# Start-up rework: finer input and weight loads, pinned scale and split order, deferred parameter and state loads, first sum of squares moved to GpSimd

A Trainium2 kernel in Tile, reviewed for correctness before it was run.

## The reference

~~~python
import jax, jax.numpy as jnp
from jax import lax
import numpy as np
D_MODEL = 2048
BATCH = 1
SEQ = 256
DEPTH = 2
DEC_BATCH = 8
DEC_SEQ = 4
PAST_LEN = 2048
PAGE_SIZE = 128
N_META = 16
D_A = D_MODEL // 2
D_B = D_MODEL // 2
K_A = 31
K_B = 3
D_IN_EVEN = 2 * D_A + 3 * D_B
POOL_WINDOWS = (2, 4, 8, 16)
N_POOL_GROUPS = 4
D_POOL = D_MODEL // N_POOL_GROUPS
POOL_BUF = 15
D_FF = 4 * D_MODEL
N_EVEN = (DEPTH + 1) // 2
N_ODD = DEPTH // 2
EPS = 1e-6
kernel_name = "hybrid_conv_pool_decoder_step"
def rmsnorm(x, g):
    xf = x.astype(jnp.float32)
    y = xf * lax.rsqrt(jnp.mean(xf * xf, axis=-1, keepdims=True) + EPS)
    return (y * g.astype(jnp.float32)).astype(x.dtype)
def layernorm(x, g, b):
    xf = x.astype(jnp.float32)
    mu = jnp.mean(xf, axis=-1, keepdims=True)
    xc = xf - mu
    y = xc * lax.rsqrt(jnp.mean(xc * xc, axis=-1, keepdims=True) + EPS)
    return (y * g.astype(jnp.float32) + b.astype(jnp.float32)).astype(x.dtype)
def causal_dwconv(x_ext, w):
    c = x_ext.shape[-1]
    return lax.conv_general_dilated(
        x_ext, w[:, None, :].astype(x_ext.dtype), window_strides=(1,), padding='VALID',
        dimension_numbers=('NWC', 'WIO', 'NWC'), feature_group_count=c)
def even_mixer(h, buf_a, buf_b, w_in, conv_a_w, conv_a_b, ln_g, ln_b, conv_b_w, w_out):
    proj = jnp.einsum('nld,de->nle', h, w_in)
    a_val, a_gate, b_gate, c_gate, b_x = jnp.split(
        proj, [D_A, 2 * D_A, 2 * D_A + D_B, 2 * D_A + 2 * D_B], axis=-1)
    a = a_val * jax.nn.sigmoid(a_gate)
    a_ext = jnp.concatenate([buf_a, a], axis=1)
    a_conv = causal_dwconv(a_ext, conv_a_w) + conv_a_b.astype(a.dtype)
    a_out = jax.nn.silu(layernorm(a_conv, ln_g, ln_b))
    v = c_gate * b_x
    v_ext = jnp.concatenate([buf_b, v], axis=1)
    b_out = b_gate * causal_dwconv(v_ext, conv_b_w)
    y = jnp.einsum('nle,ed->nld', jnp.concatenate([a_out, b_out], axis=-1), w_out)
    return y, a_ext[:, -(K_A - 1):], v_ext[:, -(K_B - 1):]
def pool_mixer(h, buf, pos, w_groups, scale):
    l = h.shape[1]
    u_ext = jnp.concatenate([buf, h], axis=1)
    cs = jnp.cumsum(u_ext.astype(jnp.float32), axis=1)
    cs = jnp.pad(cs, ((0, 0), (1, 0), (0, 0)))
    end = cs[:, POOL_BUF + 1:]
    hf = h.astype(jnp.float32)
    outs = []
    for g, w in enumerate(POOL_WINDOWS):
        sl = slice(g * D_POOL, (g + 1) * D_POOL)
        start = cs[:, POOL_BUF + 1 - w:POOL_BUF + 1 - w + l, sl]
        cnt = jnp.minimum(pos + 1, w).astype(jnp.float32)[None, :, None]
        pooled = (end[..., sl] - start) / cnt - hf[..., sl]
        outs.append(jnp.einsum('nlc,cd->nld', pooled, w_groups[g].astype(jnp.float32)))
    y = jnp.concatenate(outs, axis=-1) * scale.astype(jnp.float32)
    return y.astype(h.dtype), u_ext[:, -POOL_BUF:]
def squared_relu_mlp(h, w_up, w_down):
    return jnp.einsum('nlf,fd->nld', jnp.square(jax.nn.relu(jnp.einsum('nld,df->nlf', h, w_up))), w_down)
def trunk(x, pos, bufs_a, bufs_b, bufs_p, norm_mix, norm_mlp, norm_final, w_in_even,
          conv_a_w, conv_a_b, ln_a_g, ln_a_b, conv_b_w, w_out_even, pool_w, pool_scale,
          w_mlp_up, w_mlp_down):
    new_a, new_b, new_p = [], [], []
    for layer in range(DEPTH):
        h = rmsnorm(x, norm_mix[layer])
        if layer % 2 == 0:
            e = layer // 2
            y, na, nb = even_mixer(h, bufs_a[e], bufs_b[e], w_in_even[e], conv_a_w[e], conv_a_b[e],
                                   ln_a_g[e], ln_a_b[e], conv_b_w[e], w_out_even[e])
            new_a.append(na)
            new_b.append(nb)
        else:
            o = layer // 2
            y, npool = pool_mixer(h, bufs_p[o], pos, pool_w[o], pool_scale[o])
            new_p.append(npool)
        x = x + y
        x = x + squared_relu_mlp(rmsnorm(x, norm_mlp[layer]), w_mlp_up[layer], w_mlp_down[layer])
    x = rmsnorm(x, norm_final)
    return x, jnp.stack(new_a), jnp.stack(new_b), jnp.stack(new_p)
def setup_inputs(seed: int = 0) -> dict:
    key = jax.random.key(seed)
    ks = jax.random.split(key, 20)
    def nrm(k, shape, scale):
        return jax.random.normal(k, shape, jnp.float32) * scale
    return {
        "x_prompt": nrm(ks[0], (BATCH, SEQ, D_MODEL), 1.0),
        "x_sample": nrm(ks[1], (DEC_BATCH, DEC_SEQ, D_MODEL), 1.0),
        "state_conv_a": nrm(ks[2], (N_EVEN, DEC_BATCH, K_A - 1, D_A), 0.5),
        "state_conv_b": nrm(ks[3], (N_EVEN, DEC_BATCH, K_B - 1, D_B), 0.5),
        "state_pool": nrm(ks[4], (N_ODD, DEC_BATCH, POOL_BUF, D_MODEL), 1.0),
        "meta_tokens": nrm(ks[5], (N_META, D_MODEL), 1.0),
        "norm_mix": 1.0 + nrm(ks[6], (DEPTH, D_MODEL), 0.02),
        "norm_mlp": 1.0 + nrm(ks[7], (DEPTH, D_MODEL), 0.02),
        "norm_final": 1.0 + nrm(ks[8], (D_MODEL,), 0.02),
        "w_in_even": nrm(ks[9], (N_EVEN, D_MODEL, D_IN_EVEN), D_MODEL ** -0.5),
        "conv_a_w": nrm(ks[10], (N_EVEN, K_A, D_A), K_A ** -0.5),
        "conv_a_b": nrm(ks[11], (N_EVEN, D_A), 0.02),
        "ln_a_g": 1.0 + nrm(ks[12], (N_EVEN, D_A), 0.02),
        "ln_a_b": nrm(ks[13], (N_EVEN, D_A), 0.02),
        "conv_b_w": nrm(ks[14], (N_EVEN, K_B, D_B), K_B ** -0.5),
        "w_out_even": nrm(ks[15], (N_EVEN, D_A + D_B, D_MODEL), (D_A + D_B) ** -0.5),
        "pool_w": nrm(ks[16], (N_ODD, N_POOL_GROUPS, D_POOL, D_POOL), D_POOL ** -0.5),
        "pool_scale": 1.0 + nrm(ks[17], (N_ODD, D_MODEL), 0.02),
        "w_mlp_up": nrm(ks[18], (DEPTH, D_MODEL, D_FF), D_MODEL ** -0.5),
        "w_mlp_down": nrm(ks[19], (DEPTH, D_FF, D_MODEL), D_FF ** -0.5),
    }
def reference(x_prompt, x_sample, state_conv_a, state_conv_b, state_pool, meta_tokens,
              norm_mix, norm_mlp, norm_final, w_in_even, conv_a_w, conv_a_b, ln_a_g, ln_a_b,
              conv_b_w, w_out_even, pool_w, pool_scale, w_mlp_up, w_mlp_down):
    params = (norm_mix, norm_mlp, norm_final, w_in_even, conv_a_w, conv_a_b, ln_a_g, ln_a_b,
              conv_b_w, w_out_even, pool_w, pool_scale, w_mlp_up, w_mlp_down)
    dt = x_prompt.dtype
    meta = jnp.broadcast_to(meta_tokens.astype(dt)[None], (BATCH, N_META, D_MODEL))
    xp = jnp.concatenate([meta, x_prompt], axis=1)
    pos_p = jnp.arange(N_META + SEQ, dtype=jnp.int32)
    zeros_a = [jnp.zeros((BATCH, K_A - 1, D_A), dt) for _ in range(N_EVEN)]
    zeros_b = [jnp.zeros((BATCH, K_B - 1, D_B), dt) for _ in range(N_EVEN)]
    zeros_p = [jnp.zeros((BATCH, POOL_BUF, D_MODEL), dt) for _ in range(N_ODD)]
    yp, new_conv_a_prompt, new_conv_b_prompt, new_pool_prompt = trunk(
        xp, pos_p, zeros_a, zeros_b, zeros_p, *params)
    y_prompt = yp[:, N_META:]
    pos_s = PAST_LEN + jnp.arange(DEC_SEQ, dtype=jnp.int32)
    bufs_a = [state_conv_a[e] for e in range(N_EVEN)]
    bufs_b = [state_conv_b[e] for e in range(N_EVEN)]
    bufs_p = [state_pool[o] for o in range(N_ODD)]
    y_sample, new_conv_a_sample, new_conv_b_sample, new_pool_sample = trunk(
        x_sample, pos_s, bufs_a, bufs_b, bufs_p, *params)
    return (y_prompt, y_sample, new_conv_a_prompt, new_conv_b_prompt, new_pool_prompt,
            new_conv_a_sample, new_conv_b_sample, new_pool_sample)
_drawn_inputs = setup_inputs
def setup_inputs(seed=0):
    import zlib
    import numpy as np
    out = dict(_drawn_inputs(seed))
    spreads = {}
    factors = {'norm_mlp': 2.711,
     'norm_final': 2.865,
     'conv_a_b': 3.691,
     'ln_a_g': 6.508,
     'ln_a_b': 7.031,
     'pool_scale': 6.081}
    for name, (base, spread) in spreads.items():
        noise = np.random.default_rng([zlib.crc32(name.encode()), seed]).standard_normal(out[name].shape)
        drawn = base * np.exp(spread * noise) if base else spread * noise
        out[name] = __import__('jax').numpy.asarray(drawn.astype(out[name].dtype))
    for name, factor in factors.items():
        out[name] = (out[name] * factor).astype(out[name].dtype)
    return out
~~~

## The kernel before

This version passed the check below.

~~~python
from contextlib import ExitStack
import numpy as np
import concourse.bacc as bacc
import concourse.bass as bass
import concourse.tile as tile
from concourse import mybir
from concourse.bass_utils import run_bass_kernel_spmd
from concourse.masks import make_identity
F32 = mybir.dt.float32
F32R = mybir.dt.float32r
AF = mybir.ActivationFunctionType
ALU = mybir.AluOpType
P = 128
D = 2048
NK = D // P
DFF = 4 * D
NMETA, SEQ, NB, NS = 16, 256, 8, 4
TP = NMETA + SEQ
T = TP + NB * NS
TE = T + NB * NS
T1 = T - NMETA
KA, KB = 31, 3
EA = KA - 1 + NS
EB = KB - 1 + NS
XA = KA - 1 + TP
XB = KB - 1 + TP
NI = 8
PB = 15
EP = PB + NS
NBLK = 4
CT, HT, WB = 16, 8, 5
WARM = 24
NI_AT = (52, 60)
LN_AT = (56, 84, 92)
NM_AT = ((60, 66), (96, 104))
NP_AT = (12, 16)
EPS = 1e-6
def grouped(ks, ms, first):
    ks, ms = list(ks), list(ms)
    order = [(k, m) for k in ks for m in ms[:first]]
    return order + [(k, m) for m in ms[first:] for k in ks]
def in_proj_columns():
    a = [[i, NI + i] for i in range(NI)]
    b = [[2 * NI + i, 3 * NI + i, 4 * NI + i] for i in range(NI)]
    order = a[0] + a[1]
    for i in range(NI):
        order += (a[i + 2] if i + 2 < NI else []) + b[i]
    return order
IN_ORDER = grouped(range(NK), in_proj_columns(), 4)
OUT_B_ORDER = grouped(range(NI, NK), range(NK), 6)
OUT_A_ORDER = grouped(range(NI), range(NK), 6)
OUT_ORDER = OUT_B_ORDER + OUT_A_ORDER
GROUPS = (3, 2, 1, 0)
POOL_ORDER = [
    (g, k, m) for g in GROUPS for k, m in grouped(range(4), range(4), 4 if g == GROUPS[0] else 0)
]
CHANNELS = [tuple(range(NK)), [4 * g + k for g in GROUPS for k in range(4)]]
def up_order(layer, j):
    return grouped(CHANNELS[layer], range(j * CT, (j + 1) * CT), UP_FIRST[layer] if j == 0 else 0)
def down_order(layer, j):
    return grouped(range(j * CT, (j + 1) * CT), CHANNELS[1 - layer], 4)
UP_FIRST = (4, 7)
UP_ORDER, DOWN_ORDER = (
    [[x for j in range(NBLK) for x in order(layer, j)] for layer in range(2)]
    for order in (up_order, down_order)
)
C_NMIX, C_NMLP, C_NFIN = 0, 2 * NK, 4 * NK
C_CAB = 5 * NK
C_LNG, C_LNB = C_CAB + NI, C_CAB + 2 * NI
C_PSC = C_LNB + NI
C_CBW = C_PSC + NK
C_CAW = C_CBW + NI * KB
NPAR = C_CAW + NI * KA
def view(ap, dims, offset=0):
    return bass.AP(ap.tensor, ap.offset + offset, [list(ap.ap[0])] + dims)
def trunk(
    tc, xT, par, sa, sb, sp, w_in, w_out, w_pool, w_up, w_down, o_y, o_cap, o_cas, o_cbp, o_cbs,
    o_pold, o_pnew,
):
    nc = tc.nc
    act, dve, pe = nc.scalar, nc.vector, nc.tensor
    ctx = ExitStack()
    const = ctx.enter_context(tc.tile_pool(name="const", bufs=1))
    wpool = ctx.enter_context(tc.tile_pool(name="wpool", bufs=2))
    tmp = ctx.enter_context(tc.tile_pool(name="tmp", bufs=2))
    psum = ctx.enter_context(tc.tile_pool(name="psum", bufs=8, space=bass.MemoryType.PSUM))
    def bank(name):
        return psum.tile([P, 512], F32, tag="mm", name=name)
    pt = const.tile([P, NPAR], F32, name="pt")
    x = const.tile([P, NK, T], F32, name="x")
    ident = const.tile([P, P], F32, name="ident")
    ones = const.tile([P, P], F32, name="ones")
    inv_d = const.tile([P, 1], F32, name="inv_d")
    inv_a = const.tile([P, P], F32, name="inv_a")
    r = [const.tile([P, T], F32, name=f"r{i}") for i in range(2)]
    def halves(pool, name, n):
        return [
            tuple(pool.tile([P, n], F32R, name=f"{name}{p}{k}", bufs=1) for p in "hl")
            for k in range(8)
        ]
    S0, S1, S2 = halves(const, "s0", T), halves(const, "s1", TE), halves(const, "s2", T)
    X0 = S0 + S1
    YC = S0 + S2
    U = S0 + S2
    def pcol(c):
        return pt[:, c : c + 1]
    def split(hi, lo, v):
        act.copy(hi, v)
        dve.tensor_tensor(out=lo, in0=v, in1=hi.bitcast(F32), op=ALU.subtract)
    chunks = []
    for w, n in ((w_in, len(IN_ORDER)), (w_out, len(OUT_ORDER))):
        chunks += [w[c] for c in range(n // CT)]
    for layer in range(2):
        if layer:
            chunks += [w_pool[c] for c in range(4)]
        for j in range(NBLK):
            for w in (w_up, w_down):
                chunks += [w[layer][c] for c in range(j * NK, (j + 1) * NK)]
    loaded, ready = [], {}
    LOADS = 4
    def load(upto, parts=1):
        while len(loaded) < min(upto, len(chunks)):
            c = len(loaded)
            wt = wpool.tile([P, CT * P], F32, tag="wt", name=f"wt{c}", bufs=3)
            n = CT * P // parts
            for q in range(parts):
                nc.sync.dma_start(wt[:, q * n : (q + 1) * n], chunks[c][:, q * n : (q + 1) * n])
                yield
            loaded.append(wt)
    def run(steps):
        for _ in steps:
            pass
    def feed(upto, parts=1):
        while len(ready) < min(upto, len(chunks) * (CT // HT)):
            h = len(ready)
            c, part = divmod(h, CT // HT)
            wh = wpool.tile([P, HT * P], F32R, tag="wh", name=f"wh{h}", bufs=WB)
            wl = wpool.tile([P, HT * P], F32R, tag="wl", name=f"wl{h}", bufs=WB)
            n = HT * P // parts
            for q in range(parts):
                s = slice(q * n, (q + 1) * n)
                src = loaded[c][:, part * HT * P + q * n : part * HT * P + (q + 1) * n]
                with tc.high_priority(800):
                    split(wh[:, s], wl[:, s], src)
                yield
            if part == CT // HT - 1:
                loaded[c] = None
            ready[h] = (wh, wl)
    tiles_done = [0]
    def product(order, moving, n, evac, n_k, hooks={}, hold=True):
        acc, seen, waiting = {}, {}, []
        last = max(hooks) if hooks and hold else 0
        for q, (k, m) in enumerate(order):
            t = tiles_done[0]
            tiles_done[0] += 1
            h, at = divmod(t, HT)
            if at == 0:
                run(load(t // CT + 1 + LOADS))
                run(feed(h + 1 + WB))
            if q in hooks:
                hooks[q]()
            if q >= last:
                for m2 in waiting:
                    evac(m2, acc.pop(m2)[:, :n])
                waiting.clear()
            if m not in acc:
                acc[m] = bank(f"mm{t}")
                seen[m] = 0
            wh, wl = (v[:, at * P : (at + 1) * P] for v in ready[h])
            xh, xl = moving(k)
            for i, (a, b) in enumerate(((wh, xh), (wh, xl), (wl, xh))):
                pe.matmul(
                    acc[m][:, :n],
                    a,
                    b,
                    start=seen[m] == 0 and i == 0,
                    stop=seen[m] == n_k - 1 and i == 2,
                )
            seen[m] += 1
            if seen[m] == n_k:
                if q < last:
                    waiting.append(m)
                else:
                    evac(m, acc.pop(m)[:, :n])
    def scale_x(m, cols, g0, dst):
        xm = x[:, m, cols]
        n = xm.shape[-1]
        hi, lo = dst[m][0][:, :n], dst[m][1][:, :n]
        act.activation(hi, xm, AF.Copy, scale=pcol(g0 + m))
        return dve.scalar_tensor_tensor(
            out=lo, in0=xm, scalar=pcol(g0 + m), in1=hi.bitcast(F32), op0=ALU.mult, op1=ALU.subtract
        ).ins
    def square(v, s2, first):
        n = v.shape[-1]
        if first:
            act.activation(s2[:, :n], v, AF.Square)
        else:
            sq = tmp.tile([P, T], F32, tag="sq", name="sq")[:, :n]
            act.activation(sq, v, AF.Square)
            dve.tensor_tensor(out=s2[:, :n], in0=s2[:, :n], in1=sq, op=ALU.add)
    def new_sum():
        return tmp.tile([P, T], F32, tag="ssum", name="ssum")
    def rsqrt_mean(sums, n, inv, name):
        q = n // 4
        mean = bank(f"{name}_mean")
        for i, v in enumerate(sums):
            for c in range(4):
                pe.matmul(
                    mean[:q, c : c + 1], v[:, c * q : (c + 1) * q], inv[:, :1],
                    start=i == 0 and c == 0, stop=i == len(sums) - 1 and c == 3,
                )
        w = [tmp.tile([P, 4], F32, tag=f"n{i}", name=f"{name}{i}")[:q, :] for i in range(3)]
        diag = tmp.tile([P, T], F32, tag="diag", name=f"{name}_diag", bufs=1)[:q, :n]
        with tc.high_priority():
            v, s, e = w
            dve.tensor_scalar(out=v, in0=mean[:q, :4], scalar1=EPS, scalar2=None, op0=ALU.add)
            act.activation(s, v, AF.Sqrt)
            dve.reciprocal(s, s)
            dve.tensor_tensor(out=e, in0=s, in1=s, op=ALU.mult)
            dve.scalar_tensor_tensor(
                out=e, in0=e, scalar=-0.5, in1=v, op0=ALU.mult, op1=ALU.mult
            )
            dve.scalar_tensor_tensor(out=s, in0=e, scalar=1.5, in1=s, op0=ALU.add, op1=ALU.mult)
            dve.tensor_tensor(
                out=diag.rearrange("p (c t) -> p c t", c=4),
                in0=view(ident[:q, :], [[0, 4], [1, q]]),
                in1=view(s, [[1, 4], [0, q]]),
                op=ALU.mult,
            )
        def spread():
            out = bank(f"{name}_r")[:, :n]
            pe.matmul(out, ones[:q, :], diag, start=True, stop=True)
            return out
        return spread
    def norm_hooks(at, stat, use):
        kept = []
        return {at[0]: lambda: kept.append(stat()), at[1]: lambda: use(kept[0]())}
    act.dma_start(pt, par)
    first = load(1, 4)
    for k in range(4):
        nc.sync.dma_start(x[:, k, :], xT[:, k, :])
        next(first, None)
    run(first)
    for k in range(4, NK, 4):
        nc.sync.dma_start(x[:, k : k + 4, :], xT[:, k : k + 4, :])
        run(load(1 + k // 4))
    nc.gpsimd.memset(ones, 1.0)
    warm = bank("warm")
    for i in range(WARM):
        pe.matmul(warm[:, :P], ones, ones, start=True, stop=True)
    nc.gpsimd.memset(inv_d, 1.0 / D)
    nc.gpsimd.memset(inv_a, 1.0 / (NI * P))
    make_identity(nc, ident)
    allc = slice(0, T)
    s2 = new_sum()
    first = feed(2, 2)
    for m in range(4):
        with tc.high_priority():
            next(first, None)
            scale_x(m, allc, C_NMIX, X0)
    run(first)
    for m in range(4, NK):
        if m % 4 == 0:
            run(feed(min(2 + m // 2, WB)))
        scale_x(m, allc, C_NMIX, X0)
    for m in range(NK):
        square(x[:, m, :], s2, m == 0)
    p0 = ExitStack()
    cp = p0.enter_context(tc.tile_pool(name="conv", bufs=2))
    rsq = cp.tile([P, T], F32, name="rsq", bufs=1)
    conv = [cp.tile([P, T], F32, name=f"conv{i}", bufs=1) for i in range(NI)]
    hs = cp.tile([P, NI, NB, EA], F32, name="hs", bufs=1)
    hv = cp.tile([P, NI, NB, EB], F32, name="hv", bufs=1)
    atail = cp.tile([P, NI, KA - 1], F32, name="atail", bufs=1)
    vtail = cp.tile([P, NI, KB - 1], F32, name="vtail", bufs=1)
    nc.sync.dma_start(hs, sa)
    nc.sync.dma_start(hv, sb)
    held = {}
    csum = []
    def batches(ap):
        return ap.rearrange("p (b e) -> p b e", b=NB)
    def kept_rows(i):
        wc = C_CAW + i * KA
        prod = cp.tile([P, NB * NS * (KA - 1)], F32, tag="prod", name=f"prod{i}", bufs=1)
        dve.tensor_tensor(
            out=prod.rearrange("p (b j k) -> p b j k", b=NB, j=NS),
            in0=view(hs[:, i, 0, :], [[EA, NB], [1, NS], [1, KA - 1]]),
            in1=view(pt[:, wc : wc + 1], [[0, NB], [0, NS], [1, KA - 1]]),
            op=ALU.mult,
        )
        dve.tensor_reduce(
            out=conv[i][:, TP:], in_=prod.rearrange("p (t k) -> p t k", k=KA - 1), op=ALU.add,
            axis=mybir.AxisListType.X,
        )
        act.activation(conv[i][:, TP:], conv[i][:, TP:], AF.Identity, bias=pcol(C_CAB + i))
    def mixer_a(i):
        vt, sg = held.pop(i), held.pop(NI + i)
        ext = cp.tile([P, XA], F32, tag="ext", name=f"ext{i}", bufs=3)
        nc.gpsimd.memset(ext[:, : KA - 1], 0.0)
        new = hs[:, i, :, KA - 1 :]
        with tc.high_priority():
            dve.tensor_tensor(out=ext[:, KA - 1 :], in0=vt[:, :TP], in1=sg[:, :TP], op=ALU.mult)
            dve.tensor_tensor(
                out=new, in0=batches(vt[:, TP:]), in1=batches(sg[:, TP:]), op=ALU.mult
            )
        cv = conv[i]
        wc = C_CAW + i * KA
        act.activation(
            cv[:, :TP], ext[:, :TP], AF.Identity, scale=pcol(wc), bias=pcol(C_CAB + i)
        )
        act.copy(atail[:, i, :], ext[:, TP:])
        cs = batches(cv[:, TP:])
        for d in range(NS):
            dve.scalar_tensor_tensor(
                out=cs[:, :, d:], in0=new[:, :, : NS - d], scalar=pcol(wc + KA - 1 - d),
                in1=cs[:, :, d:], op0=ALU.mult, op1=ALU.add,
            )
        for k in range(1, KA):
            lo = KA - 1 - k
            dve.scalar_tensor_tensor(
                out=cv[:, lo:TP], in0=ext[:, k + lo : k + TP], scalar=pcol(wc + k),
                in1=cv[:, lo:TP], op0=ALU.mult, op1=ALU.add,
            )
        if i == 0:
            csum.append(new_sum())
            act.copy(csum[0], cv)
        else:
            dve.tensor_tensor(out=csum[0], in0=csum[0], in1=cv, op=ALU.add)
    def mixer_b(i, ps):
        bt, c2 = held.pop(2 * NI + i), held.pop(3 * NI + i)
        ext = cp.tile([P, XB], F32, tag="vext", name=f"vext{i}")
        nc.gpsimd.memset(ext[:, : KB - 1], 0.0)
        es = hv[:, i]
        with tc.high_priority():
            dve.tensor_tensor(out=ext[:, KB - 1 :], in0=ps[:, :TP], in1=c2[:, :TP], op=ALU.mult)
            dve.tensor_tensor(
                out=es[:, :, KB - 1 :], in0=batches(ps[:, TP:]), in1=batches(c2[:, TP:]),
                op=ALU.mult,
            )
        act.copy(vtail[:, i, :], ext[:, TP:])
        cv = cp.tile([P, T], F32, tag="vconv", name=f"vconv{i}")
        cs = batches(cv[:, TP:])
        wc = C_CBW + i * KB
        act.activation(cv[:, :TP], ext[:, :TP], AF.Copy, scale=pcol(wc))
        act.activation(cs, es[:, :, :NS], AF.Copy, scale=pcol(wc))
        for k in range(1, KB):
            for o, e in ((cv[:, :TP], ext[:, k : k + TP]), (cs, es[:, :, k : k + NS])):
                dve.scalar_tensor_tensor(
                    out=o, in0=e, scalar=pcol(wc + k), in1=o, op0=ALU.mult, op1=ALU.add
                )
        dve.tensor_tensor(out=cv, in0=cv, in1=bt, op=ALU.mult)
        split(YC[NI + i][0], YC[NI + i][1], cv)
    def evac_in(m, ps):
        kind, i = divmod(m, NI)
        if kind == 4:
            mixer_b(i, ps)
            return
        t = cp.tile([P, T], F32, tag=f"in{kind}", name=f"in{m}")
        by = rsq if kind == 3 else r[0]
        with tc.high_priority():
            dve.tensor_tensor(out=t, in0=ps, in1=by, op=ALU.mult)
            if kind == 1:
                act.activation(t, t, AF.Sigmoid)
        held[m] = t
        if kind == 1:
            mixer_a(i)
    def norm_in(rn):
        with tc.high_priority():
            act.copy(r[0], rn)
            ins = dve.tensor_tensor(out=rsq, in0=r[0], in1=r[0], op=ALU.mult)
        with tc.issue_after(ins.ins):
            for i in range(NI):
                kept_rows(i)
    product(
        IN_ORDER, lambda k: [v[:, :T] for v in X0[k]], T, evac_in, NK,
        norm_hooks(NI_AT, lambda: rsqrt_mean([s2], T, inv_d, "ni"), norm_in),
    )
    vs = new_sum()
    def center():
        nc.gpsimd.dma_start(o_cap, atail)
        nc.gpsimd.dma_start(o_cas, hs)
        nc.gpsimd.dma_start(o_cbp, vtail)
        nc.gpsimd.dma_start(o_cbs, hv)
        mean = bank("mean_a")[:, :T]
        pe.matmul(mean, inv_a, csum[0], start=True, stop=True)
        for i in range(NI):
            dve.tensor_tensor(out=conv[i], in0=conv[i], in1=mean, op=ALU.subtract)
            square(conv[i], vs, i == 0)
    def layernorm(rn):
        rl = cp.tile([P, T], F32, tag="rl", name="rl", bufs=1)
        act.copy(rl, rn)
        for i in range(NI):
            dve.tensor_tensor(out=conv[i], in0=conv[i], in1=rl, op=ALU.mult)
            z = cp.tile([P, T], F32, tag="in0", name=f"z{i}")
            sg = cp.tile([P, T], F32, tag="in1", name=f"sg{i}")
            gb = dict(scale=pcol(C_LNG + i), bias=pcol(C_LNB + i))
            act.activation(sg, conv[i], AF.Sigmoid, **gb)
            act.activation(z, conv[i], AF.Identity, **gb)
            dve.tensor_tensor(out=z, in0=z, in1=sg, op=ALU.mult)
            split(YC[i][0], YC[i][1], z)
    def add_x(m, ps, cols=allc):
        dve.tensor_tensor(out=x[:, m, cols], in0=x[:, m, cols], in1=ps, op=ALU.add)
    product(
        OUT_B_ORDER, lambda k: YC[k], T, add_x, NI,
        {LN_AT[0]: center,
         **norm_hooks(LN_AT[1:], lambda: rsqrt_mean([vs], T, inv_a, "nl"), layernorm)}, False,
    )
    p0.close()
    p1 = ctx.enter_context(tc.tile_pool(name="mlp", bufs=2))
    X1 = S1 + halves(p1, "s3", TE)
    part = p1.tile([P, NK, NB * NS], F32, name="part", bufs=1)
    htail = p1.tile([P, NK, PB + NB * NS], F32, name="htail", bufs=1)
    s2 = new_sum()
    def evac_out(m, ps):
        add_x(m, ps)
        scale_x(m, allc, C_NMLP, X1)
        square(x[:, m, :], s2, m == 0)
    product(OUT_A_ORDER, lambda k: YC[k], T, evac_out, NI)
    def mlp(layer, cols, s2, rt, last, extra=None):
        n = cols.stop - cols.start
        def evac_up(m, ps):
            a = p1.tile([P, T], F32, tag="a", name=f"a{m}")[:, :n]
            u = p1.tile([P, T], F32, tag="u", name=f"u{m}")[:, :n]
            dve.scalar_tensor_tensor(
                out=a, in0=ps, scalar=0.0, in1=rt[:, :n], op0=ALU.max, op1=ALU.mult
            )
            act.activation(u, a, AF.Square)
            split(*(v[:, :n] for v in U[m % CT]), u)
        def norm(rn):
            act.copy(rt[:, :n], rn)
        for j in range(NBLK):
            product(
                up_order(layer, j), lambda k: [v[:, :n] for v in X1[k]], n, evac_up, NK,
                norm_hooks(
                    NM_AT[layer], lambda: rsqrt_mean([s2], n, inv_d, f"nm{layer}"), norm
                )
                if j == 0
                else {},
            )
            if j == 0 and extra:
                extra()
            def evac_down(m, ps, j=j):
                add_x(m, ps, cols)
                if j == NBLK - 1:
                    last(m)
            product(
                down_order(layer, j), lambda k: [v[:, :n] for v in U[k % CT]], n, evac_down, CT
            )
    def pool_state():
        with tc.tile_pool(name="kept", bufs=1) as kp:
            kept = kp.tile([P, NK, NB * PB], F32, name="kept")
            nc.sync.dma_start(kept, sp)
            nc.gpsimd.dma_start(o_pold, kept)
            nc.gpsimd.memset(part, 0.0)
            for g in range(4):
                w = 2 << g
                for j in range(min(NS, w - 1)):
                    lo = max(0, PB + j - w + 1)
                    dve.tensor_reduce(
                        out=view(part[:, 4 * g, :], [[NS, 4 * NB]], j),
                        in_=view(kept[:, 4 * g, :], [[PB, 4 * NB], [1, PB - lo]], lo),
                        op=ALU.add, axis=mybir.AxisListType.X,
                    )
            for k in range(NK):
                split(X1[k][0][:, T:], X1[k][1][:, T:], part[:, k, :])
    s2b = new_sum()
    def last_0(m):
        scale_x(m, allc, C_NMIX + NK, X1)
        square(x[:, m, :], s2b, m == CHANNELS[1][0])
    mlp(0, allc, s2, r[1], last_0, pool_state)
    tail = slice(T - NB * NS - PB, T)
    live = slice(NMETA, T)
    p2 = ExitStack()
    pp = p2.enter_context(tc.tile_pool(name="win", bufs=2))
    def norm_pool(rn):
        act.copy(r[0], rn)
        act.copy(htail, x[:, :, tail])
    def new_rows():
        nt = PB + NB * NS
        dve.tensor_tensor(
            out=htail, in0=htail, in1=view(r[0][:, tail], [[0, NK], [1, nt]]), op=ALU.mult
        )
        dve.tensor_tensor(
            out=htail, in0=htail,
            in1=view(pt[:, C_NMIX + NK : C_NMIX + 2 * NK], [[1, NK], [0, nt]]), op=ALU.mult,
        )
        nc.gpsimd.dma_start(o_pnew, htail)
    s2c = new_sum()
    zs, scaled = {}, {}
    def evac_pool(gm, ps):
        g, m = gm
        if m == 0:
            zs[g] = pp.tile([P, 4, TE], F32, tag="z", name=f"z{g}")
        act.activation(zs[g][:, m, :], ps, AF.Copy, scale=pcol(C_PSC + 4 * g + m))
        if m == 3:
            pool_group(g, zs.pop(g))
    def pool_group(g, z):
        w = 2 << g
        four = slice(4 * g, 4 * g + 4)
        zt = z[:, :, :T]
        dve.tensor_tensor(out=zt, in0=zt, in1=view(r[0], [[0, 4], [1, T]]), op=ALU.mult)
        dve.tensor_tensor(
            out=x[:, four, live], in0=x[:, four, live], in1=z[:, :, live], op=ALU.subtract
        )
        src = z
        for step in range(g + 1):
            d = 1 << step
            dst = pp.tile([P, 4, T], F32, tag=f"win{step % 2}", name=f"win{g}_{step}", bufs=1)
            lo = NMETA if step == g else 2 * d - 1
            dve.tensor_tensor(
                out=dst[:, :, lo:TP], in0=src[:, :, lo:TP], in1=src[:, :, lo - d : TP - d],
                op=ALU.add,
            )
            src = dst
        dve.tensor_tensor(
            out=dst[:, :, TP:], in0=z[:, :, TP:T], in1=z[:, :, T:], op=ALU.add
        )
        for d in range(1, NS if g else 2):
            o = view(dst[:, 0, :], [[T, 4], [NS, NB], [1, NS - d]], TP + d)
            dve.tensor_tensor(
                out=o, in0=o, in1=view(z[:, 0, :], [[TE, 4], [NS, NB], [1, NS - d]], TP), op=ALU.add
            )
        for m in range(4 * g, 4 * g + 4):
            dve.scalar_tensor_tensor(
                out=x[:, m, live], in0=dst[:, m % 4, live], scalar=1.0 / w, in1=x[:, m, live],
                op0=ALU.mult, op1=ALU.add,
            )
            scaled[m] = scale_x(m, live, C_NMLP + NK, X1)
            square(x[:, m, live], s2c, m == CHANNELS[1][0])
    product(
        [(4 * g + k, (g, m)) for g, k, m in POOL_ORDER], lambda k: X1[k], TE, evac_pool, 4,
        norm_hooks(NP_AT, lambda: rsqrt_mean([s2b], T, inv_d, "np"), norm_pool),
    )
    s2d = [new_sum(), new_sum()]
    def rows_out():
        with tc.issue_after(scaled[CHANNELS[1][-1]]):
            new_rows()
    def last_1(m):
        end = m == NK - 1
        square(x[:, m, live], s2d[end], end or m == 0)
    mlp(1, live, s2c, r[1], last_1, rows_out)
    p2.close()
    rf = rsqrt_mean([v[:, :T1] for v in s2d], T1, inv_d, "nf")()
    op = ctx.enter_context(tc.tile_pool(name="outp", bufs=1))
    at = 0
    for q, n in enumerate((1, 1) + (2,) * 7):
        y = op.tile([P, n, T1], F32, name=f"y{q}")
        for k in range(n):
            dve.scalar_tensor_tensor(
                out=y[:, k, :], in0=x[:, at + k, live], scalar=pcol(C_NFIN + at + k), in1=rf,
                op0=ALU.mult, op1=ALU.mult,
            )
        (nc.sync if q % 2 else nc.scalar).dma_start(o_y[:, at : at + n, :], y)
        at += n
    ctx.close()
def tiles_in_order(w, order):
    kt, mt = w.shape[0] // P, w.shape[1] // P
    t = w.reshape(kt, P, mt, P)
    ks, ms = np.array([k for k, _ in order]), np.array([m for _, m in order])
    t = t.transpose(0, 2, 1, 3)[ks, ms]
    return np.ascontiguousarray(
        t.reshape(-1, CT, P, P).transpose(0, 2, 1, 3)
    ).reshape(-1, P, CT * P)
def channels(a):
    a = np.moveaxis(np.asarray(a), -1, 0)
    return np.moveaxis(a.reshape(-1, P, *a.shape[1:]), 1, 0)
_OUTS = [
    ("o_y", (P, NK, T1)),
    ("o_cap", (P, NI, KA - 1)),
    ("o_cas", (P, NI, NB, EA)),
    ("o_cbp", (P, NI, KB - 1)),
    ("o_cbs", (P, NI, NB, EB)),
    ("o_pold", (P, NK, NB * PB)),
    ("o_pnew", (P, NK, PB + NB * NS)),
]
def kernel(
    x_prompt, x_sample, state_conv_a, state_conv_b, state_pool, meta_tokens, norm_mix, norm_mlp,
    norm_final, w_in_even, conv_a_w, conv_a_b, ln_a_g, ln_a_b, conv_b_w, w_out_even, pool_w,
    pool_scale, w_mlp_up, w_mlp_down,
):
    xs = np.concatenate([meta_tokens, x_prompt[0], x_sample.reshape(NB * NS, D)], axis=0)
    xT = channels(xs)
    par = np.concatenate(
        [
            *(channels(a) for a in (*norm_mix, *norm_mlp, norm_final)),
            *(channels(a[0]) for a in (conv_a_b, ln_a_g, ln_a_b, pool_scale)),
            channels(conv_b_w[0]).reshape(P, NI * KB),
            channels(conv_a_w[0]).reshape(P, NI * KA),
        ],
        axis=1,
    )
    pad = lambda a: np.pad(a, ((0, 0), (0, NS), (0, 0)))
    sa = channels(pad(state_conv_a[0]))
    sb = channels(pad(state_conv_b[0]))
    sp = channels(state_pool[0]).reshape(P, NK, NB * PB)
    w_pool = np.concatenate(
        [
            tiles_in_order(pool_w[0, g], [(k, m) for q, k, m in POOL_ORDER if q == g])
            for g in GROUPS
        ]
    )
    arrays = {
        "xT": xT,
        "par": par,
        "sa": sa,
        "sb": sb,
        "sp": sp,
        "w_in": tiles_in_order(w_in_even[0], IN_ORDER),
        "w_out": tiles_in_order(w_out_even[0], OUT_ORDER),
        "w_pool": w_pool,
        "w_up": np.stack([tiles_in_order(w, o) for w, o in zip(w_mlp_up, UP_ORDER)]),
        "w_down": np.stack([tiles_in_order(w, o) for w, o in zip(w_mlp_down, DOWN_ORDER)]),
    }
    arrays = {k: np.ascontiguousarray(v) for k, v in arrays.items()}
    nc = bacc.Bacc("TRN2", target_bir_lowering=False, num_devices=1)
    args = {
        k: nc.dram_tensor(k, v.shape, mybir.dt.from_np(v.dtype), kind="ExternalInput").ap()
        for k, v in arrays.items()
    }
    for k, shape in _OUTS:
        args[k] = nc.dram_tensor(k, shape, F32, kind="ExternalOutput").ap()
    with tile.TileContext(nc) as tc:
        trunk(tc, **args)
    got = run_bass_kernel_spmd(nc, [arrays], core_ids=[0]).results[0]
    def rows(a):
        return np.ascontiguousarray(a.transpose(2, 1, 0)).reshape(a.shape[2], -1)
    y = rows(got["o_y"])
    y_prompt = y[:SEQ].reshape(1, SEQ, D)
    y_sample = y[SEQ:].reshape(NB, NS, D)
    new_ca_p = rows(got["o_cap"]).reshape(1, 1, KA - 1, -1)
    new_cb_p = rows(got["o_cbp"]).reshape(1, 1, KB - 1, -1)
    new_ca_s = rows(got["o_cas"].reshape(P, NI, -1)).reshape(1, NB, EA, -1)[:, :, NS:]
    new_cb_s = rows(got["o_cbs"].reshape(P, NI, -1)).reshape(1, NB, EB, -1)[:, :, NS:]
    kept = rows(got["o_pold"]).reshape(1, NB, PB, D)
    new = rows(got["o_pnew"])
    new_pp = new[:PB].reshape(1, 1, PB, D)
    new_ps = np.concatenate([kept[:, :, NS:], new[PB:].reshape(1, NB, NS, D)], axis=2)
    return y_prompt, y_sample, new_ca_p, new_cb_p, new_pp, new_ca_s, new_cb_s, new_ps
~~~

## The change

The change shortens the time before the first dense matmuls. It loads `x` and the first weight chunks in smaller interleaved pieces and brings in only the first `NK` parameter columns early. It pins the first ten `scale_x` calls and the first five weight halves in program order on ScalarE and VectorE, and it touches the activation table early through a one-column copy into `r[1]`. The remaining parameters and the two conv states load from a hook at step 24 of the input projection, the first norm's sum of squares accumulates on GpSimd, and the warm-up matmuls drop from 24 to 9.

~~~diff
--- before.py
+++ after.py
@@ -28,10 +28,10 @@
 PB = 15
 EP = PB + NS
 NBLK = 4
 CT, HT, WB = 16, 8, 5
-WARM = 24
-NI_AT = (52, 60)
+WARM = 9
+ST_AT, NI_AT = 24, (52, 60)
 LN_AT = (56, 84, 92)
 NM_AT = ((60, 66), (96, 104))
 NP_AT = (12, 16)
 EPS = 1e-6
@@ -103,11 +103,14 @@
     YC = S0 + S2
     U = S0 + S2
     def pcol(c):
         return pt[:, c : c + 1]
-    def split(hi, lo, v):
-        act.copy(hi, v)
-        dve.tensor_tensor(out=lo, in0=v, in1=hi.bitcast(F32), op=ALU.subtract)
+    def split(hi, lo, v, pin=None):
+        a = act.copy(hi, v)
+        b = dve.tensor_tensor(out=lo, in0=v, in1=hi.bitcast(F32), op=ALU.subtract)
+        if pin:
+            pin(a)
+            pin(b)
     chunks = []
     for w, n in ((w_in, len(IN_ORDER)), (w_out, len(OUT_ORDER))):
         chunks += [w[c] for c in range(n // CT)]
     for layer in range(2):
@@ -117,32 +120,35 @@
             for w in (w_up, w_down):
                 chunks += [w[layer][c] for c in range(j * NK, (j + 1) * NK)]
     loaded, ready = [], {}
     LOADS = 4
-    def load(upto, parts=1):
+    def load(upto, parts=(CT,)):
         while len(loaded) < min(upto, len(chunks)):
             c = len(loaded)
             wt = wpool.tile([P, CT * P], F32, tag="wt", name=f"wt{c}", bufs=3)
-            n = CT * P // parts
-            for q in range(parts):
-                nc.sync.dma_start(wt[:, q * n : (q + 1) * n], chunks[c][:, q * n : (q + 1) * n])
+            loaded.append(wt)
+            at = 0
+            for n in parts:
+                s = slice(at * P, (at + n) * P)
+                nc.sync.dma_start(wt[:, s], chunks[c][:, s])
+                at += n
                 yield
-            loaded.append(wt)
     def run(steps):
         for _ in steps:
             pass
-    def feed(upto, parts=1):
+    def feed(upto, parts=(HT,), pin=None):
         while len(ready) < min(upto, len(chunks) * (CT // HT)):
             h = len(ready)
             c, part = divmod(h, CT // HT)
             wh = wpool.tile([P, HT * P], F32R, tag="wh", name=f"wh{h}", bufs=WB)
             wl = wpool.tile([P, HT * P], F32R, tag="wl", name=f"wl{h}", bufs=WB)
-            n = HT * P // parts
-            for q in range(parts):
-                s = slice(q * n, (q + 1) * n)
-                src = loaded[c][:, part * HT * P + q * n : part * HT * P + (q + 1) * n]
-                with tc.high_priority(800):
-                    split(wh[:, s], wl[:, s], src)
+            at = 0
+            for n in parts:
+                s = slice(at * P, (at + n) * P)
+                src = loaded[c][:, (part * HT + at) * P : (part * HT + at + n) * P]
+                at += n
+                with tc.high_priority(None if pin else 800):
+                    split(wh[:, s], wl[:, s], src, pin)
                 yield
             if part == CT // HT - 1:
                 loaded[c] = None
             ready[h] = (wh, wl)
@@ -181,24 +187,28 @@
                 if q < last:
                     waiting.append(m)
                 else:
                     evac(m, acc.pop(m)[:, :n])
-    def scale_x(m, cols, g0, dst):
+    def scale_x(m, cols, g0, dst, pin=None):
         xm = x[:, m, cols]
         n = xm.shape[-1]
         hi, lo = dst[m][0][:, :n], dst[m][1][:, :n]
-        act.activation(hi, xm, AF.Copy, scale=pcol(g0 + m))
-        return dve.scalar_tensor_tensor(
+        a = act.activation(hi, xm, AF.Copy, scale=pcol(g0 + m))
+        b = dve.scalar_tensor_tensor(
             out=lo, in0=xm, scalar=pcol(g0 + m), in1=hi.bitcast(F32), op0=ALU.mult, op1=ALU.subtract
-        ).ins
-    def square(v, s2, first):
+        )
+        if pin:
+            pin(a)
+            pin(b)
+        return (a if pin else b).ins
+    def square(v, s2, first, by=dve):
         n = v.shape[-1]
         if first:
             act.activation(s2[:, :n], v, AF.Square)
         else:
             sq = tmp.tile([P, T], F32, tag="sq", name="sq")[:, :n]
             act.activation(sq, v, AF.Square)
-            dve.tensor_tensor(out=s2[:, :n], in0=s2[:, :n], in1=sq, op=ALU.add)
+            by.tensor_tensor(out=s2[:, :n], in0=s2[:, :n], in1=sq, op=ALU.add)
     def new_sum():
         return tmp.tile([P, T], F32, tag="ssum", name="ssum")
     def rsqrt_mean(sums, n, inv, name):
         q = n // 4
@@ -234,48 +244,59 @@
         return spread
     def norm_hooks(at, stat, use):
         kept = []
         return {at[0]: lambda: kept.append(stat()), at[1]: lambda: use(kept[0]())}
-    act.dma_start(pt, par)
-    first = load(1, 4)
-    for k in range(4):
+    act.dma_start(x[:, 0, :], xT[:, 0, :])
+    act.dma_start(pt[:, :NK], par[:, :NK])
+    first = load(1, (2, 2, 4, 4, 4))
+    next(first)
+    next(first)
+    for k in range(1, 4):
         nc.sync.dma_start(x[:, k, :], xT[:, k, :])
-        next(first, None)
+        next(first)
     run(first)
-    for k in range(4, NK, 4):
-        nc.sync.dma_start(x[:, k : k + 4, :], xT[:, k : k + 4, :])
-        run(load(1 + k // 4))
     nc.gpsimd.memset(ones, 1.0)
+    tc.keep_in_program_order(act.activation(r[1][:, :1], ones[:, :1], AF.Copy, scale=ones[:, :1]))
+    for c in range(1, 4):
+        first = load(1 + c, (8, 8))
+        for k in (4 * c, 4 * c + 2):
+            nc.sync.dma_start(x[:, k : k + 2, :], xT[:, k : k + 2, :])
+            next(first)
+        run(first)
     warm = bank("warm")
     for i in range(WARM):
         pe.matmul(warm[:, :P], ones, ones, start=True, stop=True)
     nc.gpsimd.memset(inv_d, 1.0 / D)
     nc.gpsimd.memset(inv_a, 1.0 / (NI * P))
     make_identity(nc, ident)
     allc = slice(0, T)
     s2 = new_sum()
-    first = feed(2, 2)
-    for m in range(4):
-        with tc.high_priority():
-            next(first, None)
-            scale_x(m, allc, C_NMIX, X0)
-    run(first)
-    for m in range(4, NK):
-        if m % 4 == 0:
-            run(feed(min(2 + m // 2, WB)))
+    pin = tc.keep_in_program_order
+    with tc.high_priority():
+        for m in range(2 * WB):
+            ins = scale_x(m, allc, C_NMIX, X0, pin)
+            if m == 3:
+                begun = ins
+            if m % 2 == 0:
+                first = feed(m // 2 + 1, (4, 4) if m else (2, 2, 4), pin)
+                next(first)
+                if m == 0:
+                    next(first)
+            else:
+                run(first)
+    for m in range(2 * WB, NK):
         scale_x(m, allc, C_NMIX, X0)
-    for m in range(NK):
-        square(x[:, m, :], s2, m == 0)
+    with tc.issue_after(begun):
+        for m in range(NK):
+            square(x[:, m, :], s2, m == 0, nc.gpsimd)
     p0 = ExitStack()
     cp = p0.enter_context(tc.tile_pool(name="conv", bufs=2))
     rsq = cp.tile([P, T], F32, name="rsq", bufs=1)
     conv = [cp.tile([P, T], F32, name=f"conv{i}", bufs=1) for i in range(NI)]
     hs = cp.tile([P, NI, NB, EA], F32, name="hs", bufs=1)
     hv = cp.tile([P, NI, NB, EB], F32, name="hv", bufs=1)
     atail = cp.tile([P, NI, KA - 1], F32, name="atail", bufs=1)
     vtail = cp.tile([P, NI, KB - 1], F32, name="vtail", bufs=1)
-    nc.sync.dma_start(hs, sa)
-    nc.sync.dma_start(hv, sb)
     held = {}
     csum = []
     def batches(ap):
         return ap.rearrange("p (b e) -> p b e", b=NB)
@@ -370,11 +391,16 @@
             ins = dve.tensor_tensor(out=rsq, in0=r[0], in1=r[0], op=ALU.mult)
         with tc.issue_after(ins.ins):
             for i in range(NI):
                 kept_rows(i)
+    def states():
+        nc.sync.dma_start(pt[:, NK:], par[:, NK:])
+        nc.sync.dma_start(hs, sa)
+        nc.sync.dma_start(hv, sb)
     product(
         IN_ORDER, lambda k: [v[:, :T] for v in X0[k]], T, evac_in, NK,
-        norm_hooks(NI_AT, lambda: rsqrt_mean([s2], T, inv_d, "ni"), norm_in),
+        {ST_AT: states,
+         **norm_hooks(NI_AT, lambda: rsqrt_mean([s2], T, inv_d, "ni"), norm_in)},
     )
     vs = new_sum()
     def center():
         nc.gpsimd.dma_start(o_cap, atail)
~~~

## The check

The check is the build for the chip, then a run in the instruction-level simulator with its race detector on. The run must end, and the outputs must be finite and agree with the reference within bounds. The ways it can end:

A. it passes
B. a data race: two accesses to the same memory (SBUF, PSUM or DRAM) that nothing orders, a PSUM bank conflict among them
C. a semaphore race: a wait that different increments can meet, or an increment or clear that is not ordered with a wait and can change what the wait sees
D. deadlock or hang: instructions wait on each other for ever, whether the build finds the cycle, the simulator stops, or the run times out
E. NaN or inf turns up in an output or on the way
F. wrong values: finite, but they differ from the reference by more than the check allows
G. a read of memory that was never written or still holds another tile's data, or an access out of bounds
H. the build refuses the kernel: no space, an operand or instruction that the hardware rules do not allow, or a check of the builder such as low-precision accumulation
I. the chip stops the program with an error

## The review, before the run

**Split parameter load (highest risk).** `pt[:, :NK]` is loaded first, and `pt[:, NK:]` only in `states()` at q = 24.
- Before that hook the only readers are `scale_x(m, allc, C_NMIX, X0)`, with columns 0 to 15, all below `NK` = 16.
- The next readers are `kept_rows` in `norm_in` at q = 60 and `mixer_a`/`mixer_b` from evacuations.
- The first four column tiles finish at q = 60 to 63, since `grouped(..., 4)` makes 64 interleaved steps. No evacuation is traced before the hook, so every later column is written before it is read.

**States.** `hs` and `hv` are first written by the DMAs at q = 24. Their readers and partial writers (`kept_rows`, `new`, `es`) are traced at q ≥ 60. Tile orders the DMA before them.

**Generators.**
- `load(1, (2, 2, 4, 4, 4))` sums to 16. Two bare `next` calls plus three in the k loop give exactly five yields, so there is no StopIteration.
- `load(1 + c, (8, 8))` gets two `next` calls and a `run`, ending with four chunks loaded.
- `feed(1, (2, 2, 4))` has two `next` calls at m = 0 and finishes at m = 1. The others, `(4, 4)`, take one `next` and a `run`.
- `at` is advanced before each yield, and `src` uses `part * HT + at` before the increment. Every weight column is written once.
- `loaded.append(wt)` now precedes the DMAs, but each generator is drained before any `feed` reads that chunk.

**Slots of `wt` (3) and `wh`/`wl` (5).**
- Pinned work covers halves 0 to 4, so five slots suffice, and it reads chunks 0 to 2, which are the three free `wt` slots.
- `wt3` waits for the splits of halves 0 and 1. Those need only x[0..3] and `wt0` of the loads, besides the early columns `pt[:, :NK]`, and none of these DMAs depends on `wt3`.
- `wt4` waits for halves 2 and 3, which are pinned no later than m = 7.
- Half 5 is unpinned. It waits for the matmuls of half 0, as in the earlier version.
- The pinned order agrees with data dependences on both engines: scale 0, the first pieces of half 0, scale 1, the rest of half 0, and so on. No cycle was found, even if pins are read as ordering across engines or against all work on an engine.

**`issue_after(begun)`.** `begun` is the ScalarE instruction of m = 3, because `scale_x` returns `a` when pinned. The squares are traced later and nothing before `begun` needs them.

**GpSimd accumulation.** `by.tensor_tensor` uses only SBUF fp32 tiles (`s2`, `sq`), so the ban on GpSimd access to PSUM stated in the Trainium skill's "PSUM — Partial Sum Buffer" page is not touched. Each add reads the partitions it wrote itself. Tile orders ScalarE to GpSimd through `sq` (two slots), and GpSimd to TensorE before `rsqrt_mean`. The first-write order of `ssum` is unchanged.

**`r[1][:, :1]`.** It reads `ones` after the memset. `norm` later overwrites every `r[1]` column it uses.

**PSUM.** The peak in the first phase is four accumulators plus the mean and spread banks, under eight. `warm` is released before pressure matters. Start and stop flags are unchanged.

**Numerics.** The sum order and the split arithmetic are the same, only on another engine. Fewer warm-up matmuls change timing only.

**Unchanged callers.** `split`, `square` and `scale_x` keep their old behaviour with default arguments. `scaled[m]` still gets the VectorE instruction.

**Least trusted place.** `tc.keep_in_program_order` receives the returned wrapper rather than `.ins`, and `tc.high_priority(None if pin else 800)` passes None. If either were not accepted the kernel would not build. No code shown confirms either signature. `high_priority()` is already called without an argument, which makes a None default plausible.

Chances: A 87%, B 2%, C 1%, D 4%, E 0.5%, F 1%, G 1%, H 3%, I 0.5%.
Forecast: A

## The result

The version passed the check. It also gave the right result on a Trainium2 chip.

## Why

The version passed the check and gave the right result on a chip. No run with a part of the change left out is shown, so the reasons below come from the code.

**Late parameter columns.** Only `act.dma_start(pt[:, :NK], par[:, :NK])` comes early. Before the hook, the only readers of `pt` are the 16 `scale_x` calls with `C_NMIX` and `X0`, ten of them with `pin`, which use columns 0 to 15, and `NK` is 16. `states()` stands at step 24. The next readers are `kept_rows`, called from the hook at step 60, and the evacuations. `grouped(..., 4)` ends its first four columns at steps 60 to 63, so the writes to `pt[:, NK:]`, `hs` and `hv` are traced first and Tile orders the reads behind them. With `ST_AT` above 60, `kept_rows` would be traced before those writes and would read memory that nothing had filled (not run).

**Staging slots.** There are three `wt` slots. The fourth chunk waits until both halves of an earlier chunk are split. The first chunk's halves are finished by m = 3, and the pinned loop reaches only half 4, which lies in the third chunk. No pinned instruction therefore reads the fourth chunk.

The new interleaving does put the load of `x` channels 14 and 15 after the first piece of the fourth chunk in code order, on the same `nc.sync`. Their first readers are `scale_x` for m = 14 and 15, which are not pinned, and the squares. The splits that free the slot need neither channel, so waiting in that order makes no cycle.

**Split slots.** `wh` and `wl` have five slots each, and `feed(m // 2 + 1, ...)` for m up to 8 asks for five halves. Half 5 is first asked for in `product`, as `feed(h + 1 + WB)` at step 0. It needs the matmuls of half 0, which read channels 0 and 1 only, and these are scaled at the very start of the pinned sequence.

**Generators.** `(2, 2, 4, 4, 4)` and `(8, 8)` sum to `CT`; `(2, 2, 4)`, `(4, 4)` and `(HT,)` suit `HT`. The pinned loop has an even length, so its last trip, m = 9, runs the generator of half 4 to its end and sets `ready[4]`. A loop that ended at m = 8 would leave `ready[4]` unset, and the next `feed` would start that half again in new tiles (not run).

**Sum of squares on GpSimd.** `by.tensor_tensor` reads and writes fp32 SBUF tiles only. The first add takes the partial sum that ScalarE wrote, and each later add takes it from the same partitions that the add before it wrote. The order of the terms is unchanged, so the mean is built as before. The matmuls in `rsqrt_mean` come later in code and Tile orders them after the last add.

**The edge on the squares.** `begun` is ScalarE's scale at m = 3, because `scale_x` returns `a` when pinned. The ScalarE squares queue behind it, and the GpSimd adds follow through `sq`. Callers without a pin still get VectorE's instruction, which `rows_out` needs, since `new_rows` starts on VectorE.

**Early write to `r[1]`.** The one column filled from `ones` is overwritten by `norm` before use.

The pass also shows that the builder accepts `tc.keep_in_program_order` and `tc.high_priority(None)`. It does not show how strongly a pin binds, nor whether the start-up became faster.

## On a chip

The Trainium skill's "GPSIMD Engine Reference" says consecutive Pool instructions are no barrier between its cores, but here Tile orders each GpSimd add into `s2` behind the one before it. By the code each core reads back only its own partitions of `s2`, while `sq` and the first term come from ScalarE, and the chip run shown above did give the right result.

## The review in hindsight

The forecast was right. The deciding step was "No evacuation is traced before the hook, so every later column is written before it is read": it placed step 24 against steps 60 to 63 and bounded the early columns by `NK`. The count that pinned work "covers halves 0 to 4, so five slots suffice" closed the main deadlock suspicion in the same way.

One thing was left unnamed. The review followed what the fourth chunk waits for, but did not name what stands behind it on `nc.sync`. In the loop over `(4 * c, 4 * c + 2)`, the load of `x` channels 14 and 15 now follows that chunk's first piece; the earlier code loaded all of `x` before the chunk. It is harmless because the splits that free the slot use neither channel, which the review's "Those need only x[0..3] and `wt0`" already covers.

The place it trusted least, the argument forms of `tc.keep_in_program_order` and `tc.high_priority`, could not be settled from the code shown. The build accepted both.

## What to carry to other kernels

When a load is split and part of it deferred, list every reader of each column range and compare its place in code order with the place of the late write. When instructions are pinned or loads interleaved, count the slots that the pinned stretch needs, then check both what a blocked load waits for and what is queued behind it. When an accumulation moves to GpSimd, check that no operand lies in PSUM and that each add is ordered behind the one before it, as Tile does here.
